# A change to a kernel

A Trainium2 kernel in Tile for eight cores. Each change is traced through the code before it is run; then its result is given, and at the end why.

## The inputs

From the reference program:

~~~python
D_MODEL = 1024
BATCH = 1
SEQ = 2048
DEPTH = 1
CHUNK = 64
Q_BLOCK = 128
MIX_WIDTH = D_MODEL
DIFF_WIDTH = MIX_WIDTH // 2
HGRN_WIDTH = MIX_WIDTH - DIFF_WIDTH
DIFF_HEAD_DIM = 64
DIFF_HEADS = DIFF_WIDTH // (2 * DIFF_HEAD_DIM)
HGRN_EXPAND = 128
HGRN_HEADS = HGRN_WIDTH // HGRN_EXPAND
HGRN_DK = HGRN_EXPAND
HGRN_DV = HGRN_WIDTH // HGRN_HEADS
D_FF = ((8 * D_MODEL + 3 * 256 - 1) // (3 * 256)) * 256
NORM_EPS = 1e-6
IN_WIDTHS = (
    2 * DIFF_HEADS * DIFF_HEAD_DIM,
    2 * DIFF_HEADS * DIFF_HEAD_DIM,
    DIFF_HEADS * 2 * DIFF_HEAD_DIM,
    HGRN_HEADS * HGRN_DK,
    HGRN_HEADS * HGRN_DK,
    HGRN_HEADS * HGRN_DV,
    HGRN_HEADS * HGRN_DV,
)
D_IN = sum(IN_WIDTHS)
SPLIT_POINTS = tuple(int(v) for v in np.cumsum(IN_WIDTHS)[:-1])
kernel_name = "hymba_diffattn_hgrn2_trunk"
_drawn_inputs = setup_float32
def setup_float32(seed: int = 0) -> dict:
    key = jax.random.key(0)
    ks = jax.random.split(key, 17)
    def normal(k, shape, scale):
        return jax.random.normal(k, shape, jnp.float32) * scale
    return {
        "x": normal(ks[0], (BATCH, SEQ, D_MODEL), 1.0),
        "attn_norm_g": 1.0 + normal(ks[1], (DEPTH, D_MODEL), 0.02),
        "w_in": normal(ks[2], (DEPTH, D_MODEL, D_IN), D_MODEL ** -0.5),
        "q_norm_g": 1.0 + normal(ks[3], (DEPTH, DIFF_HEAD_DIM), 0.02),
        "k_norm_g": 1.0 + normal(ks[4], (DEPTH, DIFF_HEAD_DIM), 0.02),
        "lambda_q1": normal(ks[5], (DEPTH, DIFF_HEAD_DIM), 0.1),
        "lambda_k1": normal(ks[6], (DEPTH, DIFF_HEAD_DIM), 0.1),
        "lambda_q2": normal(ks[7], (DEPTH, DIFF_HEAD_DIM), 0.1),
        "lambda_k2": normal(ks[8], (DEPTH, DIFF_HEAD_DIM), 0.1),
        "subln_g": 1.0 + normal(ks[9], (DEPTH, 2 * DIFF_HEAD_DIM), 0.02),
        "lower_bounds": normal(ks[10], (DEPTH, HGRN_HEADS * HGRN_DK), 0.1),
        "hgrn_norm_g": 1.0 + normal(ks[11], (DEPTH, HGRN_DV), 0.02),
        "w_out": normal(ks[12], (DEPTH, MIX_WIDTH, D_MODEL), MIX_WIDTH ** -0.5),
        "ffn_norm_g": 1.0 + normal(ks[13], (DEPTH, D_MODEL), 0.02),
        "w_gate": normal(ks[14], (DEPTH, D_MODEL, D_FF), D_MODEL ** -0.5),
        "w_up": normal(ks[15], (DEPTH, D_MODEL, D_FF), D_MODEL ** -0.5),
        "w_down": normal(ks[16], (DEPTH, D_FF, D_MODEL), D_FF ** -0.5),
    }
def setup_float32(seed=0):
    import zlib
    import numpy as np
    out = dict(_drawn_inputs(seed))
    spreads = {}
    factors = {'q_norm_g': 4.432,
     'k_norm_g': 5.52,
     'lambda_q1': 8.0,
     'lambda_k2': 2.952,
     'subln_g': 4.934,
     'hgrn_norm_g': 6.869,
     'ffn_norm_g': 4.325}
    for name, (base, spread) in spreads.items():
        noise = np.random.default_rng([zlib.crc32(name.encode()), seed]).standard_normal(out[name].shape)
        drawn = base * np.exp(spread * noise) if base else spread * noise
        out[name] = __import__('jax').numpy.asarray(drawn.astype(out[name].dtype))
    for name, factor in factors.items():
        out[name] = (out[name] * factor).astype(out[name].dtype)
    return out
def setup_inputs():
    return {k: jnp.asarray(v).astype(jnp.bfloat16) for k, v in setup_float32(0).items()}
~~~

## The kernel

This version passes the check below.

~~~python
import math
import numpy as np
import ml_dtypes
from concourse import mybir
import concourse.bass as bass
AF = mybir.ActivationFunctionType
ALU = mybir.AluOpType
AX = mybir.AxisListType
BF = mybir.dt.bfloat16
F16 = mybir.dt.float16
F32 = mybir.dt.float32
U16 = mybir.dt.uint16
EPS = 1e-6
BIG = 30000.0
GROUPS = [list(range(8))]
def input_shard_spec():
    return {"x": (None, ("core_a", "core_b", "hbm"), None)}
def _tables():
    s = np.arange(128)[:, None]
    t = np.arange(128)[None, :]
    def level(m):
        return (s // (2 * m) == t // (2 * m)) & (s % (2 * m) < m) & (t % (2 * m) >= m)
    lv = [level(64), level(32), level(16), level(8), (s // 8 == t // 8) & (s <= t)]
    m0 = lv[0].astype(ml_dtypes.bfloat16)
    mk = np.stack(lv[1:], 1).astype(np.uint16)
    ident = np.eye(128)
    blk = (s // 64 == t // 64).astype(np.float64)
    ka = np.zeros((8, 3, 2048), np.float16)
    qa = np.zeros((3, 1024), np.float16)
    b = (np.arange(2048) // 64) % 4
    a = (np.arange(1024) // 64) % 2
    for core in range(8):
        p = core % 2
        ka[core, 0] = 1.0
        for aa in range(2):
            ka[core, 1 + aa] = (b > 2 * p + aa)
    for aa in range(2):
        qa[1 + aa] = np.where(a == aa, -BIG, 0.0)
    wt = np.zeros((8, 72), np.float32)
    for core in range(8):
        for j in range(8):
            for i in range(8):
                wt[core, j * 8 + i] = 1.0 if j < i < core else 0.0
            wt[core, 64 + j] = 0.0 if j < core else 1.0e4
    u = np.uint16
    pk = np.concatenate([blk.astype(ml_dtypes.bfloat16).view(u), ident.astype(ml_dtypes.bfloat16).view(u),
                         (-ident).astype(np.float16).view(u), m0.view(u), mk.reshape(128, 512)], 1)
    ka = np.repeat(ka[:, :, None], 2, 2)
    qa = np.repeat(qa[:, None], 2, 1)
    return dict(idh=ident.astype(np.float16), pk=np.ascontiguousarray(pk), ka=ka, qa=qa, wt=wt)
def kernel(tc, ins, outs):
    nc = tc.nc
    out = outs[0]
    T = {k: nc.inline_tensor(v, name="tab_" + k) for k, v in _tables().items()}
    W_WO, W_WG, W_R1, W_T, W_R3, W_M = 0, 16384, 61440, 106496, 118784, 163840
    A_X, A_HT = W_M, W_M + 4096
    A_KA, A_QA, A_VA = W_M + 8192, W_M + 16384, W_M + 20480
    A_Z = W_M + 24640 + 32
    A_Z = (A_Z + 31) // 32 * 32
    A_MIX = A_HT
    with (
        tc.tile_pool(name="const", bufs=1) as cp,
        tc.tile_pool(name="small", bufs=4) as sp,
        tc.tile_pool(name="map", bufs=1) as mp,
        tc.tile_pool(name="ps", bufs=3, space=bass.MemoryType.PSUM) as pp,
        tc.tile_pool(name="ps2", bufs=5, space=bass.MemoryType.PSUM) as pp2,
    ):
        def mm(shape, dt=F32):
            return pp.tile(shape, dt, name="mm", tag="mm")
        def st(shape, dt=F32):
            return pp2.tile(shape, dt, name="st", tag="st")
        def dup(ap, n):
            return ap.unsqueeze(0).to_broadcast([n] + list(ap.shape))
        def dep(inst, on):
            tc.add_manual_dep(inst.ins, on.ins.name, mybir.DependencyInfo(mybir.DependencyClass.Sync, mybir.DependencyReason.DATA),
                              reason="queue order")
        def at(shape, dt, off, name):
            return mp.tile(shape, dt, name=name, offset=off)
        xt = at([128, 2, 1024], BF, A_X, "xt")
        xd = ins["x"][0].rearrange("(t p) d -> p t d", p=128)
        nc.sync.dma_start(out=xt[:, 0], in_=xd[:, 0])
        nc.sync.dma_start(out=xt[:, 1], in_=xd[:, 1])
        nc.scalar.preload_act_table_set("natural_log_exp_and_others")
        def cload(name, shape, dt, src, eng=None):
            t = cp.tile(shape, dt, name=name)
            (eng or nc.gpsimd).dma_start(out=t[:], in_=src)
            return t
        idh = cload("idh", [128, 128], F16, T["idh"][:], nc.scalar)
        ag = cload("ag", [128, 8], BF, ins["attn_norm_g"][0].rearrange("(k p) -> p k", p=128), nc.scalar)
        wid = ins["w_in"][0].rearrange("(k p) e -> p k e", p=128)
        NQ, NK, NV, NQR, NF, NI, NG = range(7)
        slot = {}
        order = [NK, NQ, NV, NF, NI, NQR, NG]
        for i, n in enumerate(order):
            w = at([128, 8, 512], BF, W_R1 + i * 8192, f"win{n}")
            nc.sync.dma_start(out=w[:, 0:4], in_=wid[:, 0:4, n * 512:(n + 1) * 512])
            nc.sync.dma_start(out=w[:, 4:8], in_=wid[:, 4:8, n * 512:(n + 1) * 512])
            slot[n] = w
        pk = cload("pk", [128, 1024], U16, T["pk"][:], nc.scalar)
        blk, idb, nidh, m0 = (pk[:, i * 128:(i + 1) * 128].bitcast(d) for i, d in enumerate([BF, BF, F16, BF]))
        mk = pk[:, 512:1024].rearrange("p (l n) -> p l n", l=4)
        qg = cp.tile([128, 1], BF, name="qg")
        kg = cp.tile([128, 1], BF, name="kg")
        for g, n in ((kg, "k_norm_g"), (qg, "q_norm_g")):
            for j in range(2):
                nc.gpsimd.dma_start(out=g[j * 64:j * 64 + 64, :], in_=ins[n][0].rearrange("(p o) -> p o", o=1))
        lamv = cp.tile([128, 4, 64], BF, name="lamv")
        for i, n in enumerate(["lambda_q1", "lambda_q2", "lambda_k1", "lambda_k2"]):
            nc.gpsimd.dma_start(out=lamv[:, i], in_=ins[n][0:1, :].to_broadcast([128, 64]))
        sg = cload("sg", [128, 1], BF, ins["subln_g"][0].rearrange("(p o) -> p o", o=1))
        hg = cload("hg", [128, 1], BF, ins["hgrn_norm_g"][0].rearrange("(p o) -> p o", o=1))
        fg = cload("fg", [128, 8], BF, ins["ffn_norm_g"][0].rearrange("(k p) -> p k", p=128))
        pid = nc.gpsimd.partition_id()
        wt = cp.tile([128, 72], F32, name="wt")
        nc.gpsimd.dma_start(out=wt[:], in_=T["wt"][bass.ds(pid, 1), :].to_broadcast([128, 72]))
        sil = []
        KA = at([67, 2, 2048], F16, A_KA, "KA")
        QA = at([67, 2, 1024], F16, A_QA, "QA")
        VA = at([128, 16, 130], BF, A_VA, "VA")
        nc.gpsimd.dma_start(out=KA[64:67], in_=T["ka"][bass.ds(pid, 1)].rearrange("o r j n -> (o r) j n"))
        nc.gpsimd.dma_start(out=QA[64:67], in_=T["qa"][:])
        eps64 = cp.tile([128, 1], F32, name="eps64")
        nc.vector.memset(eps64[:], 64 * EPS)
        eps = cp.tile([128, 1], F32, name="eps")
        nc.vector.memset(eps[:], EPS)
        onesb = cp.tile([128, 128], BF, name="onesb")
        nc.vector.memset(onesb[:], 1.0)
        zb = cp.tile([128, 512], BF, name="zb")
        nc.vector.memset(zb[:], 0.0)
        wp = st([128, 512])
        for _ in range(12):
            nc.tensor.matmul(wp[:], onesb[:], zb[:], start=True, stop=True)
        scm = cp.tile([128, 4, 256], BF, name="scm")
        nc.gpsimd.memset(scm[:], 1.0)
        nc.gpsimd.memset(scm[:, :, 0:1], 0.0)
        hT = at([128, 8, 256], F16, A_HT, "hT")
        for t in range(2):
            junk = at([128, 1024], BF, W_R3 + t * 2048, f"junk{t}")
            xn = at([128, 1024], F16, W_R3 + 4096 + t * 2048, f"xn{t}")
            ss = sp.tile([128, 1], F32, name="ss")
            nc.scalar.activation(junk[:], xt[:, t], AF.Square, accum_out=ss[:])
            ln = sp.tile([128, 1], F32, name="ln")
            nc.scalar.activation(ln[:], ss[:], AF.Ln, scale=1.0 / 1024, bias=eps[:])
            rs = sp.tile([128, 1], F32, name="rs")
            nc.scalar.activation(rs[:], ln[:], AF.Exp, scale=-0.5)
            nc.vector.tensor_scalar(xn[:], xt[:, t], rs[:], None, op0=ALU.mult)
            pt = mm([128, 8, 128], F16)
            for k in range(8):
                nc.tensor.transpose(pt[:, k], xn[:, k * 128:(k + 1) * 128], idh[:])
            hev = nc.vector.tensor_mul(hT[:, :, t * 128:(t + 1) * 128], pt[:],
                                       ag[:].unsqueeze(2).to_broadcast([128, 8, 128]))
        kgf = cp.tile([128, 1], F32, name="kgf")
        qgf = cp.tile([128, 1], F32, name="qgf")
        with tc.issue_after(hev.ins):
            nc.vector.tensor_copy(kgf[:], kg[:])
            nc.vector.tensor_copy(qgf[:], qg[:])
        def projT(n, half):
            ps = st([128, 2, 256])
            for m in range(2):
                c = (half * 2 + m) * 128
                for k in range(8):
                    nc.tensor.matmul(ps[:, m], slot[n][:, k, c:c + 128], hT[:, k], start=(k == 0), stop=(k == 7))
            return ps
        def projN(n, t):
            ps = st([128, 512])
            for k in range(8):
                nc.tensor.matmul(ps[:], hT[:, k, t * 128:(t + 1) * 128], slot[n][:, k], start=(k == 0), stop=(k == 7))
            return ps
        ksrc = at([128, 8, 256], F16, A_Z, "ksrc")
        qsrc = at([128, 8, 128], F16, A_Z + 4096, "qsrc")
        vsrc = at([128, 8, 2, 130], BF, A_Z + 6144, "vsrc")
        nc.gpsimd.memset(vsrc[:, :, :, 128:130], 1.0)
        def qknorm(n, half, gvec):
            ps = projT(n, half)
            o = W_R3 + 8192 + ((half + (0 if n == NK else 2)) % 2) * 6144
            sq = at([128, 2, 256], BF, o, f"sq{n}{half}")
            nc.scalar.activation(sq[:], ps[:], AF.Square)
            p2 = mm([128, 512])
            nc.tensor.matmul(p2[:], blk, sq[:].rearrange("p a b -> p (a b)"), start=True, stop=True)
            rt = at([128, 2, 256], F32, o + 2048, f"rt{n}{half}")
            rtf = rt[:].rearrange("p a b -> p (a b)")
            if n == NK:
                nc.scalar.activation(rtf, p2[:], AF.Ln, scale=1.0 / 64, bias=eps[:])
            else:
                nc.scalar.activation(rtf, p2[:], AF.Ln, bias=eps64[:])
            nc.scalar.activation(rtf, rtf, AF.Exp, scale=-0.5)
            return ps, rt
        for half in range(2):
            ps, rt = qknorm(NK, half, kgf)
            kv = ksrc[:].rearrange("p (h r) n -> p h r n", r=2)
            hs = slice(half * 2, half * 2 + 2)
            nc.vector.scalar_tensor_tensor(kv[:, hs, 0], ps[:], kgf[:], rt[:], op0=ALU.mult, op1=ALU.mult)
            nc.vector.tensor_copy(kv[:, hs, 1], kv[:, hs, 0])
        with tc.collective(replica_groups=GROUPS, shared_outs=[KA[0:64]], sems=1) as cc:
            incs = 0
            for j in range(2):
                incs += cc.remote_dma_broadcast_einops(KA[0:64, j].rearrange("p (r n) -> p r n", r=8), ksrc[j * 64:j * 64 + 64],
                                                       remote_sem=cc.sems[0], rearrange="R p S n -> S p R n")
            cc.wait_inc(cc.sems[0], incs, acquire=[KA[0:64]])
        for half in range(2):
            ps, rt = qknorm(NQ, half, qgf)
            qv = qsrc[:].rearrange("p (h r) n -> p h (r n)", r=2)
            nc.vector.scalar_tensor_tensor(qv[:, half * 2:half * 2 + 2], ps[:], qgf[:], rt[:], op0=ALU.mult, op1=ALU.mult)
        with tc.collective(replica_groups=GROUPS, shared_outs=[QA[0:64]], sems=1) as cc:
            incs = 0
            for j in range(2):
                incs += cc.remote_dma_broadcast_einops(QA[0:64, j].rearrange("p (r n) -> p r n", r=8), qsrc[j * 64:j * 64 + 64],
                                                       remote_sem=cc.sems[0], rearrange="R p S n -> S p R n")
            cc.wait_inc(cc.sems[0], incs, acquire=[QA[0:64]])
        for t in range(2):
            ps = projN(NV, t)
            vv = vsrc[:].rearrange("p (h r) j n -> p h r j n", r=2)
            nc.vector.tensor_copy(vv[:, :, 0, t, 0:128], ps[:].rearrange("p (h n) -> p h n", h=4))
            vcopy = nc.vector.tensor_copy(vv[:, :, 1, t, 0:128], vv[:, :, 0, t, 0:128]).ins
        with tc.collective(replica_groups=GROUPS, shared_outs=[VA[:]], sems=1) as cc:
            inc = cc.remote_dma_broadcast_einops(VA[:].rearrange("p (r j) n -> p r (j n)", r=8), vsrc[:].rearrange("p s j n -> p s (j n)"),
                                                 remote_sem=cc.sems[0], rearrange="R p S n -> S p R n")
            vsend = cc.last_trigger
            cc.wait_inc(cc.sems[0], inc, acquire=[VA[:]])
        with tc.issue_after(vcopy):
            lp = sp.tile([128, 2, 64], F32, name="lp", bufs=1)
            nc.vector.tensor_mul(lp[:], lamv[:, 0:2], lamv[:, 2:4])
            ls = sp.tile([128, 2], F32, name="ls")
            nc.vector.reduce_sum(ls[:], lp[:], axis=AX.X)
            le = sp.tile([128, 2], F32, name="le")
            nc.scalar.activation(le[:], ls[:], AF.Exp)
            nlam = cp.tile([128, 1], F32, name="nlam")
            lam_init = 0.8 - 0.6 * math.exp(-0.3 * 0)
            nc.vector.scalar_tensor_tensor(nlam[:], le[:, 1:2], -lam_init, le[:, 0:1], op0=ALU.add, op1=ALU.subtract)
            sgf = cp.tile([128, 1], F32, name="sgf")
            nc.vector.tensor_scalar(sgf[:], sg[:], 1.0 - lam_init, None, op0=ALU.mult)
            hgf = cp.tile([128, 1], F32, name="hgf")
            nc.vector.tensor_copy(hgf[:], hg[:])
        R = W_R3
        bc = at([128, 4, 256], F32, R, "bc")
        kh = at([128, 4, 256], BF, R + 20480, "kh")
        qh = at([128, 4, 256], BF, R + 22528, "qh")
        gT = at([128, 4, 256], BF, R + 24576, "gT")
        vh = at([128, 2, 512], BF, R + 26624, "vh")
        def fl(t):
            return t[:].rearrange("p a b -> p (a b)")
        fa = at([128, 4, 256], F32, R + 28672, "fa")
        fb = at([128, 4, 256], F32, R + 32768, "fb")
        for half in range(2):
            ps = projT(NF, half)
            nc.vector.tensor_scalar_max(fa[:, half * 2:half * 2 + 2], ps[:], -16.0)
        nc.scalar.activation(fb[:], fa[:], AF.Exp, scale=-1.0)
        nc.scalar.activation(fb[:], fb[:], AF.Ln, bias=1.0)
        nc.vector.tensor_tensor_scan(fl(bc), fl(scm), fl(fb), 0.0, op0=ALU.mult, op1=ALU.add)
        nc.gpsimd.tensor_add(fa[:], fa[:], fb[:])
        nc.scalar.activation(kh[:], fa[:], AF.Exp, scale=-1.0)
        for t in range(2):
            ps = projN(NI, t)
            nc.vector.tensor_copy(vh[:, t], ps[:])
        def silu(n, dst):
            for half in range(2):
                ps = projT(n, half)
                hs = slice(half * 2, half * 2 + 2)
                o = R + 36864 + (half % 2) * 4096
                c = at([128, 2, 256], F32, o, f"slc{n}{half}")
                e = at([128, 2, 256], F32, o + 2048, f"sle{n}{half}")
                nc.vector.tensor_scalar_max(c[:], ps[:], -40.0)
                nc.scalar.activation(e[:], c[:], AF.Exp, scale=-1.0)
                nc.scalar.activation(e[:], e[:], AF.Ln, bias=1.0)
                nc.scalar.activation(e[:], e[:], AF.Exp, scale=-1.0)
                nc.gpsimd.tensor_mul(dst[:, hs], c[:], e[:])
        silu(NQR, qh)
        silu(NG, gT)
        chain = []
        def wload(dst, src, after=None):
            d = nc.sync.dma_start(out=dst, in_=src)
            if len(chain) >= 2:
                dep(d, chain[-2])
            if after is not None:
                dep(d, after)
            chain.append(d)
        wo = at([128, 8, 1024], BF, W_WO, "wo")
        wod = ins["w_out"][0].rearrange("(k p) e -> p k e", p=128)
        for k in range(0, 8, 2):
            wload(wo[:, k:k + 2], wod[:, k:k + 2], after=vsend if k == 0 else None)
        wg = at([128, 8, 2816], BF, W_WG, "wg")
        wgd = ins["w_gate"][0].rearrange("(k p) e -> p k e", p=128)
        for k in range(8):
            for hf in range(2):
                wload(wg[:, k, hf * 1408:(hf + 1) * 1408], wgd[:, k, hf * 1408:(hf + 1) * 1408])
        Dl = at([128, 4, 256], F32, R + 28672, "Dl")
        nc.vector.tensor_sub(Dl[:], bc[:], bc[:, :, 255:256].to_broadcast([128, 4, 256]))
        El = at([128, 4, 256], BF, R + 4096, "El")
        nc.scalar.activation(El[:], Dl[:], AF.Exp)
        kl = at([128, 4, 256], BF, R + 6144, "kl")
        nc.vector.tensor_mul(kl[:], kh[:], El[:])
        pt = mm([128, 2, 4, 128], BF)
        for t in range(2):
            for h in range(4):
                nc.tensor.transpose(pt[:, t, h], kl[:, h, t * 128:(t + 1) * 128], idb)
        kt = at([128, 2, 4, 128], BF, R + 8192, "kt")
        nc.vector.tensor_copy(kt[:], pt[:])
        pu = mm([128, 4, 128])
        for h in range(4):
            for t in range(2):
                nc.tensor.matmul(pu[:, h], kt[:, t, h], vh[:, t, h * 128:(h + 1) * 128], start=(t == 0), stop=(t == 1))
        us = at([128, 520], U16, R + 10240, "us")
        nc.scalar.copy(us[:, 0:512].bitcast(BF), pu[:].rearrange("p a b -> p (a b)"))
        nc.vector.tensor_copy(us[:, 512:520].bitcast(F32), bc[:, :, 255])
        UG = at([128, 8, 520], U16, A_Z, "UG")
        with tc.collective(replica_groups=GROUPS, shared_outs=[UG[:]], sems=1) as cc:
            inc = cc.remote_dma_broadcast_einops(UG[:], us[:], remote_sem=cc.sems[0], repeat="R p f -> S p R f")
            cc.wait_inc(cc.sems[0], inc, acquire=[UG[:]])
        mixT = at([128, 8, 256], BF, A_MIX, "mixT")
        wu = at([128, 8, 2816], BF, W_R1, "wu")
        wud = ins["w_up"][0].rearrange("(k p) e -> p k e", p=128)
        for k in range(8):
            for hf in range(2):
                wload(wu[:, k, hf * 1408:(hf + 1) * 1408], wud[:, k, hf * 1408:(hf + 1) * 1408])
        odT = at([128, 8, 128], BF, W_T + 8192, "odT")
        NP = [0]
        def pass1(c):
            n = 256 * (c + 1)
            qc = slice(c * 128, (c + 1) * 128)
            parts = (n + 511) // 512
            mh = sp.tile([128, 2], F16, name="mh")
            mpt = sp.tile([128, 2, 4], F32, name="mpt") if parts > 1 else None
            for pi in range(parts):
                k0 = pi * 512
                kn = min(512, n - k0)
                for j in range(2):
                    S = st([128, 512])
                    last = k0 + kn == n
                    spans = [(0, kn, 65)] if not last else ([(0, 256, 65)] if kn == 512 else []) + [(kn - 256, 256, 67)]
                    for o, w, kk in spans:
                        nc.tensor.matmul(S[:, o:o + w], QA[0:kk, j, qc], KA[0:kk, j, k0 + o:k0 + o + w], start=True, stop=True)
                    dst = mh[:, j:j + 1] if parts == 1 else mpt[:, j, pi:pi + 1]
                    nc.vector.reduce_max(dst, S[:, 0:kn], axis=AX.X)
            if parts > 1:
                nc.vector.reduce_max(mh[:], mpt[:, :, 0:parts], axis=AX.X)
            pm = mm([128, 2, 128])
            for j in range(2):
                nc.tensor.matmul(pm[64:65, j], mh[:, j:j + 1], nidh, start=True, stop=True)
            nc.scalar.copy(QA[64:65, :, qc], pm[64:65])
        def pass2(c):
            nk = 2 * (c + 1)
            qc = slice(c * 128, (c + 1) * 128)
            po = mm([128, 2, 256])
            for k0 in range(0, nk, 4):
                kn = min(4, nk - k0)
                for j in range(2):
                    S = st([128, 4, 128])
                    P = at([128, 4, 128], BF, W_T + (NP[0] % 8) * 1024, f"P{c}{j}{k0}")
                    NP[0] += 1
                    for k in range(kn):
                        kb = k0 + k
                        kk = 67 if kb >= nk - 2 else 65
                        nc.tensor.matmul(S[:, k], KA[0:kk, j, kb * 128:(kb + 1) * 128], QA[0:kk, j, qc], start=True, stop=True)
                    nc.scalar.activation(P[:, 0:kn], S[:, 0:kn], AF.Exp)
                    for k in range(kn):
                        kb = k0 + k
                        nc.tensor.matmul(po[:, j, 0:130], P[:, k], VA[:, kb], start=(kb == 0 and j == 0), stop=(kb == nk - 1 and j == 1))
            r = sp.tile([128, 2], F32, name="r")
            nc.vector.reciprocal(r[:], po[:, :, 128])
            c1 = sp.tile([128, 1], F32, name="c1")
            nc.vector.tensor_mul(c1[:], r[:, 1:2], nlam[:])
            o0 = sp.tile([128, 128], F32, name="o0", bufs=2)
            nc.scalar.mul(o0[:], po[:, 0, 0:128], r[:, 0:1])
            od = sp.tile([128, 128], F32, name="od", bufs=2)
            nc.vector.scalar_tensor_tensor(od[:], po[:, 1, 0:128], c1[:], o0[:], op0=ALU.mult, op1=ALU.add)
            jk = sp.tile([128, 128], BF, name="jk", bufs=2)
            ss = sp.tile([128, 1], F32, name="ss2")
            nc.scalar.activation(jk[:], od[:], AF.Square, accum_out=ss[:])
            ln = sp.tile([128, 1], F32, name="ln2")
            nc.scalar.activation(ln[:], ss[:], AF.Ln, scale=1.0 / 128, bias=eps[:])
            rs = sp.tile([128, 1], F32, name="rs2")
            nc.scalar.activation(rs[:], ln[:], AF.Exp, scale=-0.5)
            on = sp.tile([128, 128], BF, name="on", bufs=2)
            nc.vector.tensor_scalar(on[:], od[:], rs[:], None, op0=ALU.mult)
            pt = mm([128, 128], BF)
            nc.tensor.transpose(pt[:], on[:], idb)
            nc.vector.tensor_scalar(odT[:, c], pt[:], sgf[:], None, op0=ALU.mult)
        corder = [7, 6, 5, 4, 3, 2, 1, 0]
        pass1(corder[0])
        pass1(corder[1])
        for i, c in enumerate(corder):
            pass2(c)
            if i + 2 < 8:
                pass1(corder[i + 2])
        qb = at([128, 4, 256], BF, R + 18432, "qb")
        Eb = at([128, 4, 256], BF, R + 12288, "Eb")
        nc.scalar.activation(Eb[:], bc[:], AF.Exp, scale=-1.0)
        nc.vector.tensor_mul(qb[:], qh[:], Eb[:])
        KL = [at([128, 1024], BF, R + 4096 + i * 4096, f"KL{i}") for i in range(2)]
        QL = [at([128, 1024], BF, R + 6144 + i * 4096, f"QL{i}") for i in range(2)]
        sc0 = at([128, 4, 256], BF, R + 14336, "sc0")
        sc1 = at([128, 4, 128], BF, R + 16384, "sc1")
        sct = [sc0[:, :, 0:128], sc1[:]]
        def level(li, m):
            nb = 1024 // (2 * m) if m > 4 else 128
            w = 1024 // nb
            b3 = fl(bc).rearrange("p (n w) -> p n w", n=nb)
            D = at([128, nb, w], F32, R + 28672 + (li % 2) * 4096, f"D{li}")
            E = at([128, nb, w], BF, R + 36864 + (li % 2) * 4096, f"E{li}")
            kv, qv, kh3, qh3 = (fl2.rearrange("p (n w) -> p n w", n=nb) for fl2 in (KL[li % 2][:], QL[li % 2][:], fl(kh), fl(qh)))
            if m > 4:
                lo, up = slice(0, m), slice(m, 2 * m)
                rf = b3[:, :, m - 1:m].to_broadcast([128, nb, m])
                nc.gpsimd.tensor_sub(D[:, :, lo], b3[:, :, lo], rf)
                nc.gpsimd.tensor_sub(D[:, :, up], rf, b3[:, :, up])
                nc.scalar.activation(E[:], D[:], AF.Exp)
                nc.vector.tensor_mul(kv[:, :, lo], kh3[:, :, lo], E[:, :, lo])
                nc.vector.tensor_mul(qv[:, :, up], qh3[:, :, up], E[:, :, up])
            else:
                E2 = at([128, nb, w], BF, R + 36864 + 2048 + (li % 2) * 4096, f"F{li}")
                nc.gpsimd.tensor_sub(D[:], b3, b3[:, :, 3:4].to_broadcast([128, nb, w]))
                nc.scalar.activation(E[:], D[:], AF.Exp)
                nc.scalar.activation(E2[:], D[:], AF.Exp, scale=-1.0)
                nc.vector.tensor_mul(kv, kh3, E[:])
                nc.vector.tensor_mul(qv, qh3, E2[:])
            return (x[:].rearrange("p (h n) -> p h n", h=4) for x in (KL[li % 2], QL[li % 2]))
        for i in range(2):
            nc.gpsimd.memset(sct[i], 0.0)
        for li, m in ((0, 4), (1, 128), (2, 8)):
            K4, Q4 = level(li, m)
            if m == 128:
                ps = mm([128, 4, 128])
                for h in range(4):
                    nc.tensor.matmul(ps[:, h], K4[:, h, 0:128], Q4[:, h, 128:256], start=True, stop=True)
                nc.scalar.copy(sc0[:, :, 128:256], ps[:])
                continue
            for t in range(2):
                ps = mm([128, 4, 128])
                for h in range(4):
                    nc.tensor.matmul(ps[:, h], K4[:, h, t * 128:(t + 1) * 128], Q4[:, h, t * 128:(t + 1) * 128], start=True, stop=True)
                nc.vector.copy_predicated(sct[t], mk[:, {4: 3, 8: 2}[m]].unsqueeze(1).to_broadcast([128, 4, 128]), ps[:])
        for li, m in ((3, 64), (4, 32), (5, 16)):
            K4, Q4 = level(li, m)
            for t in range(2):
                ps = mm([128, 4, 128])
                for b0 in range(0, 128, 2 * m):
                    for h in range(4):
                        o = t * 128 + b0
                        nc.tensor.matmul(ps[b0:b0 + m, h, 0:m], K4[:, h, o:o + m], Q4[:, h, o + m:o + 2 * m], start=True, stop=True)
                for b0 in range(0, 128, 2 * m):
                    nc.scalar.copy(sct[t][b0:b0 + m, :, b0 + m:b0 + 2 * m], ps[b0:b0 + m, :, 0:m])
        pr = sp.tile([128, 4, 8, 8], F32, name="pr", bufs=1)
        Bv = UG[:, :, 512:520].bitcast(F32).rearrange("p i h -> p h i")
        for h in range(4):
            nc.gpsimd.tensor_mul(pr[:, h], Bv[:, h].unsqueeze(1).to_broadcast([128, 8, 8]),
                                 wt[:, 0:64].rearrange("p (j i) -> p j i", j=8))
        sm = sp.tile([128, 4, 8], F32, name="sm", bufs=1)
        nc.vector.reduce_sum(sm[:], pr[:], axis=AX.X)
        nc.vector.tensor_add(sm[:], sm[:], wt[:, 64:72].unsqueeze(1).to_broadcast([128, 4, 8]))
        wj = sp.tile([128, 4, 8], F32, name="wj", bufs=1)
        nc.scalar.activation(wj[:], sm[:], AF.Exp, scale=-1.0)
        uw = at([128, 7, 4, 128], BF, R + 28672, "uw")
        psS = mm([128, 512])
        for j in range(7):
            nc.gpsimd.tensor_mul(uw[:, j], UG[:, j, 0:512].bitcast(BF).rearrange("p (h n) -> p h n", h=4),
                                 wj[:, :, j:j + 1].to_broadcast([128, 4, 128]))
        for j in range(7):
            nc.tensor.matmul(psS[:], idb, uw[:, j].rearrange("p h n -> p (h n)"), start=(j == 0), stop=(j == 6))
        S_in = at([128, 4, 128], BF, R + 17408, "S_in")
        nc.scalar.copy(S_in[:].rearrange("p h n -> p (h n)"), psS[:])
        for hp in range(2):
            po = mm([128, 2, 256])
            for hh in range(2):
                h = hp * 2 + hh
                nc.tensor.matmul(po[:, hh], vh[:, 0, h * 128:(h + 1) * 128], sc0[:, h], start=True, stop=False)
                nc.tensor.matmul(po[:, hh, 128:256], vh[:, 1, h * 128:(h + 1) * 128], sc1[:, h], start=False, stop=False)
                nc.tensor.matmul(po[:, hh], S_in[:, h], qb[:, h], start=False, stop=True)
            sq = at([128, 2, 256], BF, R + 36864 + hp * 4096, f"osq{hp}")
            nc.scalar.activation(sq[:], po[:], AF.Square)
            p2 = mm([128, 512])
            nc.tensor.matmul(p2[:], onesb[:], sq[:].rearrange("p a b -> p (a b)"), start=True, stop=True)
            rt = at([128, 2, 256], F32, R + 36864 + 1024 + hp * 4096, f"ort{hp}")
            rtf = rt[:].rearrange("p a b -> p (a b)")
            nc.scalar.activation(rtf, p2[:], AF.Ln, scale=1.0 / 128, bias=eps[:])
            nc.scalar.activation(rtf, rtf, AF.Exp, scale=-0.5)
            nc.gpsimd.tensor_mul(rt[:], rt[:], gT[:, hp * 2:hp * 2 + 2])
            nc.vector.scalar_tensor_tensor(mixT[:, 4 + hp * 2:6 + hp * 2], po[:], hgf[:], rt[:], op0=ALU.mult, op1=ALU.mult)
        with tc.collective(replica_groups=GROUPS, shared_outs=[mixT[:, 0:4]], sems=1) as cc:
            inc = cc.remote_dma_broadcast_einops(mixT[:, 0:4].rearrange("p h (r n) -> p (h r) n", r=2), odT[:],
                                                 remote_sem=cc.sems[0], rearrange="R p S n -> S p R n")
            cc.wait_inc(cc.sems[0], inc, acquire=[mixT[:, 0:4]])
        wd = at([128, 22, 1024], BF, W_R3, "wd")
        wdd = ins["w_down"][0].rearrange("(k p) e -> p k e", p=128)
        for k in range(0, 22, 2):
            wload(wd[:, k:k + 2], wdd[:, k:k + 2])
        x1 = at([128, 2, 1024], F32, A_Z, "x1")
        h2T = at([128, 2, 8, 128], BF, A_KA + 11264, "h2T")
        S4 = [[st([128, 512]) for hf in range(2)] for t in range(2)]
        def wout(t, ks):
            for hf in range(2):
                for k in ks:
                    nc.tensor.matmul(S4[t][hf][:], mixT[:, k, t * 128:(t + 1) * 128], wo[:, k, hf * 512:(hf + 1) * 512],
                                     start=(k == 4), stop=(k == 3))
        wout(0, range(4, 8))
        wout(1, range(4, 8))
        for t in range(2):
            wout(t, range(4))
            for hf in range(2):
                nc.vector.tensor_add(x1[:, t, hf * 512:(hf + 1) * 512], S4[t][hf][:], xt[:, t, hf * 512:(hf + 1) * 512])
            junk = at([128, 1024], BF, W_T + t * 2048, f"junkf{t}")
            ss = sp.tile([128, 2], F32, name="ssf")
            for hf in range(2):
                hs = slice(hf * 512, (hf + 1) * 512)
                nc.scalar.activation(junk[:, hs], x1[:, t, hs], AF.Square, accum_out=ss[:, hf:hf + 1])
            s2 = sp.tile([128, 1], F32, name="s2f")
            nc.vector.tensor_add(s2[:], ss[:, 0:1], ss[:, 1:2])
            ln = sp.tile([128, 1], F32, name="ln")
            nc.scalar.activation(ln[:], s2[:], AF.Ln, scale=1.0 / 1024, bias=eps[:])
            rs = sp.tile([128, 1], F32, name="rs")
            nc.scalar.activation(rs[:], ln[:], AF.Exp, scale=-0.5)
            xn = at([128, 1024], BF, W_T + 4096 + t * 2048, f"xnf{t}")
            pt = mm([128, 8, 128], BF)
            for hf in range(2):
                hs = slice(hf * 512, (hf + 1) * 512)
                nc.vector.tensor_scalar(xn[:, hs], x1[:, t, hs], rs[:], None, op0=ALU.mult)
                for k in range(hf * 4, hf * 4 + 4):
                    nc.tensor.transpose(pt[:, k], xn[:, k * 128:(k + 1) * 128], idb)
            nc.vector.tensor_mul(h2T[:, t], pt[:], fg[:].unsqueeze(2).to_broadcast([128, 8, 128]))
        outv = out[0].rearrange("(r t p) c -> t p r c", r=8, t=2)
        for t in range(2):
            ff = at([128, 22, 128], BF, A_KA + t * 5632, f"ff{t}")
            for f0 in range(0, 22, 4):
                fn = min(4, 22 - f0)
                pg = st([128, 4, 128])
                pu = st([128, 4, 128])
                for f in range(fn):
                    fc = slice((f0 + f) * 128, (f0 + f + 1) * 128)
                    for k in range(8):
                        nc.tensor.matmul(pg[:, f], wg[:, k, fc], h2T[:, t, k], start=(k == 0), stop=(k == 7))
                for f in range(fn):
                    fc = slice((f0 + f) * 128, (f0 + f + 1) * 128)
                    for k in range(8):
                        nc.tensor.matmul(pu[:, f], wu[:, k, fc], h2T[:, t, k], start=(k == 0), stop=(k == 7))
                sl = at([128, 4, 128], BF, W_T + 8192 + (f0 // 4 % 2) * 1024, f"sl{t}{f0}")
                nc.scalar.activation(sl[:, 0:fn], pg[:, 0:fn], AF.Silu)
                nc.vector.tensor_mul(ff[:, f0:f0 + fn], pu[:, 0:fn], sl[:, 0:fn])
            cuts = [0, 512, 1024] if t == 0 else [0, 384, 768, 1024]
            for i, (c0, c1) in enumerate(zip(cuts, cuts[1:])):
                w = c1 - c0
                S = mm([128, 512])
                for f in range(22):
                    nc.tensor.matmul(S[:, 0:w], ff[:, f], wd[:, f, c0:c1], start=(f == 0), stop=(f == 21))
                y = at([128, 512], BF, W_T + 10240 + i % 2 * 1024, f"y{t}{i}")
                nc.vector.tensor_add(y[:, 0:w], S[:, 0:w], x1[:, t, c0:c1])
                ev = at([128, 8, w], BF, W_WO + i % 2 * 8192, f"ev{t}{i}")
                with tc.collective(replica_groups=GROUPS, shared_outs=[ev[:]], sems=1) as cc:
                    inc = cc.remote_dma_broadcast_einops(ev[:], y[:, 0:w], remote_sem=cc.sems[0], repeat="R p f -> S p R f")
                    cc.wait_inc(cc.sems[0], inc, acquire=[ev[:]])
                nc.sync.dma_start(out=outv[t][:, :, c0:c1], in_=ev[:])
~~~

## The check

Each version is built for the chip and then run in the instruction-level simulator with its race detector on. The run must end, and the outputs must be finite and agree with the reference within bounds. A version can fail by a data race, a semaphore race, a deadlock, NaN or inf, wrong values, a read of memory that it has not written, or a refusal by the build. The simulator fills memory that was never written with NaN and refuses most reads of bytes that still belong to an earlier tile. Tile gives a tile its slot at its first write; tiles of one tag take their slots in the order in which the code first writes them, while other ready work may be reordered; a deadlock over slots is found when the kernel is built. The race detector takes semaphore waits and drains, with what follows from them, as order. Queue order serves between TensorE's matmuls and transposes, except in the row-tile case below; on another engine it does not order a compute instruction's write after an earlier compute instruction's read, whatever the distance. It also counts as data races, when nothing orders them, two engines on one PSUM bank and 32-partition quadrant, reads included; two matmuls from different row tiles of one tiling mode into one bank and quadrant; and two Pool instructions in which different Q7 cores both read or both write the same 16 partitions, the cores being counted from each operand's start partition. A wait on an engine's compute instruction covers its earlier compute instructions. Most reads of SBUF or PSUM bytes last written under another tensor's name are refused, padding included.

## Change 1, to the kernel above

~~~diff
--- before.py
+++ after.py
@@ -62,20 +62,24 @@
         tc.tile_pool(name="const", bufs=1) as cp,
         tc.tile_pool(name="small", bufs=4) as sp,
         tc.tile_pool(name="map", bufs=1) as mp,
-        tc.tile_pool(name="ps", bufs=3, space=bass.MemoryType.PSUM) as pp,
-        tc.tile_pool(name="ps2", bufs=5, space=bass.MemoryType.PSUM) as pp2,
+        tc.tile_pool(name="ps", bufs=1, space=bass.MemoryType.PSUM) as pp,
     ):
-        def mm(shape, dt=F32):
-            return pp.tile(shape, dt, name="mm", tag="mm")
-        def st(shape, dt=F32):
-            return pp2.tile(shape, dt, name="st", tag="st")
-        def dup(ap, n):
-            return ap.unsqueeze(0).to_broadcast([n] + list(ap.shape))
+        def ring(tag, bufs):
+            return lambda shape, dt=F32: pp.tile(shape, dt, name=tag, tag=tag, bufs=bufs)
+        st, po_, mm, hg_ = ring("st", 4), ring("po", 2), ring("mm", 1), ring("hg", 1)
         def dep(inst, on):
             tc.add_manual_dep(inst.ins, on.ins.name, mybir.DependencyInfo(mybir.DependencyClass.Sync, mybir.DependencyReason.DATA),
                               reason="queue order")
         def at(shape, dt, off, name):
             return mp.tile(shape, dt, name=name, offset=off)
+        chain = []
+        def wload(dst, src, after=None):
+            d = nc.sync.dma_start(out=dst, in_=src)
+            if len(chain) >= 3:
+                dep(d, chain[-3])
+            if after is not None:
+                dep(d, after)
+            chain.append(d)
         xt = at([128, 2, 1024], BF, A_X, "xt")
         xd = ins["x"][0].rearrange("(t p) d -> p t d", p=128)
         nc.sync.dma_start(out=xt[:, 0], in_=xd[:, 0])
@@ -93,8 +97,8 @@
         order = [NK, NQ, NV, NF, NI, NQR, NG]
         for i, n in enumerate(order):
             w = at([128, 8, 512], BF, W_R1 + i * 8192, f"win{n}")
-            nc.sync.dma_start(out=w[:, 0:4], in_=wid[:, 0:4, n * 512:(n + 1) * 512])
-            nc.sync.dma_start(out=w[:, 4:8], in_=wid[:, 4:8, n * 512:(n + 1) * 512])
+            for hf in range(2):
+                wload(w[:, hf * 4:hf * 4 + 4], wid[:, hf * 4:hf * 4 + 4, n * 512:(n + 1) * 512])
             slot[n] = w
         pk = cload("pk", [128, 1024], U16, T["pk"][:], nc.scalar)
         blk, idb, nidh, m0 = (pk[:, i * 128:(i + 1) * 128].bitcast(d) for i, d in enumerate([BF, BF, F16, BF]))
@@ -144,7 +148,7 @@
             rs = sp.tile([128, 1], F32, name="rs")
             nc.scalar.activation(rs[:], ln[:], AF.Exp, scale=-0.5)
             nc.vector.tensor_scalar(xn[:], xt[:, t], rs[:], None, op0=ALU.mult)
-            pt = mm([128, 8, 128], F16)
+            pt = po_([128, 8, 128], F16)
             for k in range(8):
                 nc.tensor.transpose(pt[:, k], xn[:, k * 128:(k + 1) * 128], idh[:])
             hev = nc.vector.tensor_mul(hT[:, :, t * 128:(t + 1) * 128], pt[:],
@@ -175,7 +179,7 @@
             o = W_R3 + 8192 + ((half + (0 if n == NK else 2)) % 2) * 6144
             sq = at([128, 2, 256], BF, o, f"sq{n}{half}")
             nc.scalar.activation(sq[:], ps[:], AF.Square)
-            p2 = mm([128, 512])
+            p2 = po_([128, 512])
             nc.tensor.matmul(p2[:], blk, sq[:].rearrange("p a b -> p (a b)"), start=True, stop=True)
             rt = at([128, 2, 256], F32, o + 2048, f"rt{n}{half}")
             rtf = rt[:].rearrange("p a b -> p (a b)")
@@ -191,32 +195,29 @@
             hs = slice(half * 2, half * 2 + 2)
             nc.vector.scalar_tensor_tensor(kv[:, hs, 0], ps[:], kgf[:], rt[:], op0=ALU.mult, op1=ALU.mult)
             nc.vector.tensor_copy(kv[:, hs, 1], kv[:, hs, 0])
-        with tc.collective(replica_groups=GROUPS, shared_outs=[KA[0:64]], sems=1) as cc:
-            incs = 0
-            for j in range(2):
-                incs += cc.remote_dma_broadcast_einops(KA[0:64, j].rearrange("p (r n) -> p r n", r=8), ksrc[j * 64:j * 64 + 64],
-                                                       remote_sem=cc.sems[0], rearrange="R p S n -> S p R n")
-            cc.wait_inc(cc.sems[0], incs, acquire=[KA[0:64]])
         for half in range(2):
             ps, rt = qknorm(NQ, half, qgf)
             qv = qsrc[:].rearrange("p (h r) n -> p h (r n)", r=2)
             nc.vector.scalar_tensor_tensor(qv[:, half * 2:half * 2 + 2], ps[:], qgf[:], rt[:], op0=ALU.mult, op1=ALU.mult)
-        with tc.collective(replica_groups=GROUPS, shared_outs=[QA[0:64]], sems=1) as cc:
-            incs = 0
-            for j in range(2):
-                incs += cc.remote_dma_broadcast_einops(QA[0:64, j].rearrange("p (r n) -> p r n", r=8), qsrc[j * 64:j * 64 + 64],
-                                                       remote_sem=cc.sems[0], rearrange="R p S n -> S p R n")
-            cc.wait_inc(cc.sems[0], incs, acquire=[QA[0:64]])
         for t in range(2):
             ps = projN(NV, t)
             vv = vsrc[:].rearrange("p (h r) j n -> p h r j n", r=2)
             nc.vector.tensor_copy(vv[:, :, 0, t, 0:128], ps[:].rearrange("p (h n) -> p h n", h=4))
             vcopy = nc.vector.tensor_copy(vv[:, :, 1, t, 0:128], vv[:, :, 0, t, 0:128]).ins
-        with tc.collective(replica_groups=GROUPS, shared_outs=[VA[:]], sems=1) as cc:
-            inc = cc.remote_dma_broadcast_einops(VA[:].rearrange("p (r j) n -> p r (j n)", r=8), vsrc[:].rearrange("p s j n -> p s (j n)"),
-                                                 remote_sem=cc.sems[0], rearrange="R p S n -> S p R n")
+        with tc.collective(replica_groups=GROUPS, shared_outs=[KA[0:64], QA[0:64], VA[:]], sems=3) as cc:
+            ki = qi = 0
+            for j in range(2):
+                ki += cc.remote_dma_broadcast_einops(KA[0:64, j].rearrange("p (r n) -> p r n", r=8), ksrc[j * 64:j * 64 + 64],
+                                                     remote_sem=cc.sems[0], rearrange="R p S n -> S p R n")
+            for j in range(2):
+                qi += cc.remote_dma_broadcast_einops(QA[0:64, j].rearrange("p (r n) -> p r n", r=8), qsrc[j * 64:j * 64 + 64],
+                                                     remote_sem=cc.sems[1], rearrange="R p S n -> S p R n")
+            vi = cc.remote_dma_broadcast_einops(VA[:].rearrange("p (r j) n -> p r (j n)", r=8), vsrc[:].rearrange("p s j n -> p s (j n)"),
+                                                remote_sem=cc.sems[2], rearrange="R p S n -> S p R n")
             vsend = cc.last_trigger
-            cc.wait_inc(cc.sems[0], inc, acquire=[VA[:]])
+            cc.wait_inc(cc.sems[0], ki, acquire=[KA[0:64]])
+            cc.wait_inc(cc.sems[1], qi, acquire=[QA[0:64]])
+            cc.wait_inc(cc.sems[2], vi, acquire=[VA[:]])
         with tc.issue_after(vcopy):
             lp = sp.tile([128, 2, 64], F32, name="lp", bufs=1)
             nc.vector.tensor_mul(lp[:], lamv[:, 0:2], lamv[:, 2:4])
@@ -266,14 +267,6 @@
                 nc.gpsimd.tensor_mul(dst[:, hs], c[:], e[:])
         silu(NQR, qh)
         silu(NG, gT)
-        chain = []
-        def wload(dst, src, after=None):
-            d = nc.sync.dma_start(out=dst, in_=src)
-            if len(chain) >= 2:
-                dep(d, chain[-2])
-            if after is not None:
-                dep(d, after)
-            chain.append(d)
         wo = at([128, 8, 1024], BF, W_WO, "wo")
         wod = ins["w_out"][0].rearrange("(k p) e -> p k e", p=128)
         for k in range(0, 8, 2):
@@ -289,13 +282,13 @@
         nc.scalar.activation(El[:], Dl[:], AF.Exp)
         kl = at([128, 4, 256], BF, R + 6144, "kl")
         nc.vector.tensor_mul(kl[:], kh[:], El[:])
-        pt = mm([128, 2, 4, 128], BF)
+        pt = hg_([128, 2, 4, 128], BF)
         for t in range(2):
             for h in range(4):
                 nc.tensor.transpose(pt[:, t, h], kl[:, h, t * 128:(t + 1) * 128], idb)
         kt = at([128, 2, 4, 128], BF, R + 8192, "kt")
         nc.vector.tensor_copy(kt[:], pt[:])
-        pu = mm([128, 4, 128])
+        pu = hg_([128, 4, 128])
         for h in range(4):
             for t in range(2):
                 nc.tensor.matmul(pu[:, h], kt[:, t, h], vh[:, t, h * 128:(h + 1) * 128], start=(t == 0), stop=(t == 1))
@@ -340,7 +333,7 @@
         def pass2(c):
             nk = 2 * (c + 1)
             qc = slice(c * 128, (c + 1) * 128)
-            po = mm([128, 2, 256])
+            po = po_([128, 2, 256])
             for k0 in range(0, nk, 4):
                 kn = min(4, nk - k0)
                 for j in range(2):
@@ -419,20 +412,20 @@
         for li, m in ((0, 4), (1, 128), (2, 8)):
             K4, Q4 = level(li, m)
             if m == 128:
-                ps = mm([128, 4, 128])
+                ps = hg_([128, 4, 128])
                 for h in range(4):
                     nc.tensor.matmul(ps[:, h], K4[:, h, 0:128], Q4[:, h, 128:256], start=True, stop=True)
                 nc.scalar.copy(sc0[:, :, 128:256], ps[:])
                 continue
             for t in range(2):
-                ps = mm([128, 4, 128])
+                ps = hg_([128, 4, 128])
                 for h in range(4):
                     nc.tensor.matmul(ps[:, h], K4[:, h, t * 128:(t + 1) * 128], Q4[:, h, t * 128:(t + 1) * 128], start=True, stop=True)
                 nc.vector.copy_predicated(sct[t], mk[:, {4: 3, 8: 2}[m]].unsqueeze(1).to_broadcast([128, 4, 128]), ps[:])
         for li, m in ((3, 64), (4, 32), (5, 16)):
             K4, Q4 = level(li, m)
             for t in range(2):
-                ps = mm([128, 4, 128])
+                ps = hg_([128, 4, 128])
                 for b0 in range(0, 128, 2 * m):
                     for h in range(4):
                         o = t * 128 + b0
@@ -450,7 +443,7 @@
         wj = sp.tile([128, 4, 8], F32, name="wj", bufs=1)
         nc.scalar.activation(wj[:], sm[:], AF.Exp, scale=-1.0)
         uw = at([128, 7, 4, 128], BF, R + 28672, "uw")
-        psS = mm([128, 512])
+        psS = hg_([128, 512])
         for j in range(7):
             nc.gpsimd.tensor_mul(uw[:, j], UG[:, j, 0:512].bitcast(BF).rearrange("p (h n) -> p h n", h=4),
                                  wj[:, :, j:j + 1].to_broadcast([128, 4, 128]))
@@ -459,7 +452,7 @@
         S_in = at([128, 4, 128], BF, R + 17408, "S_in")
         nc.scalar.copy(S_in[:].rearrange("p h n -> p (h n)"), psS[:])
         for hp in range(2):
-            po = mm([128, 2, 256])
+            po = hg_([128, 2, 256])
             for hh in range(2):
                 h = hp * 2 + hh
                 nc.tensor.matmul(po[:, hh], vh[:, 0, h * 128:(h + 1) * 128], sc0[:, h], start=True, stop=False)
@@ -509,7 +502,7 @@
             rs = sp.tile([128, 1], F32, name="rs")
             nc.scalar.activation(rs[:], ln[:], AF.Exp, scale=-0.5)
             xn = at([128, 1024], BF, W_T + 4096 + t * 2048, f"xnf{t}")
-            pt = mm([128, 8, 128], BF)
+            pt = po_([128, 8, 128], BF)
             for hf in range(2):
                 hs = slice(hf * 512, (hf + 1) * 512)
                 nc.vector.tensor_scalar(xn[:, hs], x1[:, t, hs], rs[:], None, op0=ALU.mult)
@@ -537,7 +530,7 @@
             cuts = [0, 512, 1024] if t == 0 else [0, 384, 768, 1024]
             for i, (c0, c1) in enumerate(zip(cuts, cuts[1:])):
                 w = c1 - c0
-                S = mm([128, 512])
+                S = po_([128, 512])
                 for f in range(22):
                     nc.tensor.matmul(S[:, 0:w], ff[:, f], wd[:, f, c0:c1], start=(f == 0), stop=(f == 21))
                 y = at([128, 512], BF, W_T + 10240 + i % 2 * 1024, f"y{t}{i}")
~~~

### Trace

1. Hunks in order.
- Pools: `ps` (3 banks) and `ps2` (5 banks) become one pool with four tags, `ring("st", 4), ring("po", 2), ring("mm", 1), ring("hg", 1)`. `dup` goes. `wload` and `chain` move up, with depth 3 in place of 2.
- Win loads: 14 half loads now go through `wload`.
- Norm transposes `pt` and `p2` of `qknorm`: tag `po`.
- Three collectives (K, Q, V) become one with `sems=3`, placed after the V copies.
- HGRN `pt`, `pu`, level `ps`, `psS` and the output `po`: tag `hg`.
- `po` in `pass2`, `pt` of the FFN norm and `S` of the down projection: tag `po`.
- Unchanged on `mm`: `pm`, `pt` of `pass2`, `p2` of the HGRN output.

2. Space and names. Banks: 4+2+1+1 = 8, and the Trainium skill's PSUM page gives 8 banks of 2 KiB per partition. The largest tiles are [128,512] F32 and [128,8,128] in a 2-byte type, each 2048 bytes, one bank. `bufs=` on a tile call already occurs at `sp.tile([128, 2, 64], F32, name="lp", bufs=1)`. `dup` and `pp2` have no remaining caller. `po_` and `hg_` do not shadow the local `po` or the gain tile `hg`. `wload` needs `nc`, `dep` and `chain`, defined above it. Names are in order.

3. Win chain by hand. Entries 0, 1, 2 carry no dep, since `len(chain) >= 3` is false. Entry 3 waits for 0, and entry 13 (second half of NG) waits for 10. The first `wo` load is entry 14: it waits for 11 and for `vsend`. Every `chain[-3]` target is an earlier DMA on the same issuing queue, so the chain itself has no backward edge. Does `vsend` need something that SP issues later? The V send needs `vsrc`, from `projN(NV, t)`, whose weights are entries 4 and 5. All of these precede entry 14. Dropping from depth 2 to 3 only removes order between weight loads with disjoint destinations (`wg[:, k, hf*1408...]`, `wu[:, k, ...]`). Reuse of W_R1 by `wu` is ordered by the releases of the win tiles, not by the chain. No cycle here.

4. Ring `po`, opening part. First writes: `pt` t=0, `pt` t=1, then `p2` for NK half 0. The last needs slot 0 back, which is free after `hev` of t=0 has read `pt`. `p2` NK half 1 needs slot 1. Each `p2` is read by a single `Ln`. Meanwhile `ps` holds one `st` slot until `scalar_tensor_tensor`, and that needs `rt` and the gain (`kgf` or `qgf`). Two live `st` tiles at most are needed, of four.

5. Ring `mm`, one bank. Order of first writes: `pm` of c=7, `pm` of 6, `pt` of 7, `pm` of 5, `pt` of 6, ..., `pm` of 0, `pt` of 1 with no `pm` after, `pt` of 0, then the two `p2`. Question: can a holder wait for a later tile of the tag? `pm` is released by `nc.scalar.copy(QA[64:65, :, qc], pm[64:65])`, which, besides the matmuls that write `pm`, waits only for earlier accesses of those QA columns. `pass1` of c reads only `QA[0:65]` of its own `qc`, already done before `mh` exists. `pt` is released by the write to `odT[:, c]`. Neither needs another `mm` tile. `pm` of 5 comes after `pt` of 7 in both code and ring, and `pt` of 7 needs `po`, P and `nlam`, none of which depends on `pm` of 5. One slot suffices, only slower.

6. Ring `st` in attention. `pass1(7)`: n=2048, four parts by two j, eight S tiles, each released by one `reduce_max`. `pass2(7)`: nk=16, four k0 by two j, eight S tiles, each released by `Exp` into P. P rotates over eight places at W_T; the ninth P waits for a matmul into `po` to finish. `po` of a third `pass2` waits for the first one's `reciprocal`, `mul` and `scalar_tensor_tensor`. All waits point back in code order. The last c=0 has nk=2 and one k0.

7. Ring `hg`, one bank. `pt` (kl transposes) is released by the copy to `kt`; `pu`'s matmuls read `kt`, so `pu` follows it anyway. `pu` is released by `nc.scalar.copy(us...)`. Level tiles: li=0 t=0, t=1, then li=1, li=2 t=0, t=1, then six more for li 3..5, each read only by its own copies. `psS` is released by the copy to `S_in`. `po` hp=0 lives until `mixT` is written, which needs `p2` on `mm`; `po` hp=1 waits behind it. Does `mm` in turn need `hg`? Every `mm` tile before `p2` belongs to attention, which reads no level result. No crossing cycle.

8. Early HGRN work. With its own bank, the level work may now run during attention. Fixed-offset places such as KL1 (R+8192) over `kt` and QL1 (R+10240) over `us` are overlaps that Tile orders by release: QL1 waits until the `us` send has read it. D of li=0 lies over `Dl`, whose reader is the `El` activation, earlier.

9. `st` at the end. `S4` takes all four slots. Between its first and last use the loop allocates only `pt = po_(...)`, not `st`. The first `pg` waits for the `x1` adds of t=0, which need `wout(0, range(4))`, earlier PE work. Four is exactly enough. Later `pg` and `pu` use two, and `S` rotates over two `po` banks.

10. PSUM bits and banks. `pass2`'s `start=(kb == 0 and j == 0)` clears the whole bank once; j=1 at kb=0 then overwrites where bits are clear, as the Trainium skill's PSUM page describes. This is independent of which bank the tag gives. The HGRN `po` starts hh=1 after hh=0 has stopped. Transposes overwrite, with even counts. ACT and DVE both read `po` in `pass2` (`mul`, `reciprocal`); Tile serializes a same-bank pair within a tile. A bank passing between tiles goes through release. Level 3..5 outputs differ in column tile only, with all 128 rows contracted, so the row-tile rule is not touched.

11. Merged collective. Sends: K j=0,1 raise `sems[0]` and sum into `ki`; Q j=0,1 raise `sems[1]` into `qi`; V raises `sems[2]` into `vi`. Each semaphore has one wait for its complete sum, so no wait can be met by another's increments. `acquire` names KA, QA, VA with its own semaphore. All sends precede all waits on each core, so no core holds a peer's data behind its own wait. Are the receive areas free? KA ends at A_KA+8192, QA at +12288, VA at +16448; these bytes have no earlier tile, and `KA[64:67]` is on disjoint partitions. `vsrc` columns 128:130 come from the memset, 0:128 from the copies.

12. UG at A_Z overlies ksrc, qsrc and vsrc. Its remote writers need the sends' reads finished; `UG` in `shared_outs` puts this on the releases of the three sources. How the release counts a send's local completion lies in unseen builder lines.

13. Weighing. No slot cycle, bank overrun, mixed semaphore or unwritten read follows from the printed lines. The riskiest new access is the read of KA, QA and VA after one shared collective, closed by `cc.wait_inc(cc.sems[0], ki, acquire=[KA[0:64]])` and its two siblings. The next is the exact fit of `S4` in four `st` slots, closed by `pt = po_([128, 8, 128], BF)`. The forecast is a pass.

Verdict before the run: it passes the check (chance of passing: 83 in 100).

### Result

The version passed the check.

## Why change 1 passed

A near version deadlocked:

~~~text
concourse.bass_interp.DeadlockException: Deadlock detected!
Tile hg_1574 (needed by I-1575, InstMatmult from kernel.py::464) is waiting for a slot of tag 'hg' (without tag= or offset=, a tile's tag is its name) of pool 'ps' (bufs=1); all of that tag's slots are held by hg_1565.
Tile ev00_2109 (needed by I-2110, InstRemoteDMABroadcastHostgenTriggerAnt from kernel.py::539) is waiting for a slot of tag 'offset=0 bytes=8192 bufs=1 align_bytes=32' of pool 'map' (bufs=1); live tiles on the bytes of that tag's free slots: wo_545.
If the tiles on a line above must be live at the same time, raise bufs= for their tag or give some of them another tag.
[cut]
~~~

From that version to this one:

~~~diff
--- before.py
+++ after.py
@@ -461,5 +461,5 @@
             sq = at([128, 2, 256], BF, R + 36864 + hp * 4096, f"osq{hp}")
             nc.scalar.activation(sq[:], po[:], AF.Square)
-            p2 = hg_([128, 512])
+            p2 = mm([128, 512])
             nc.tensor.matmul(p2[:], onesb[:], sq[:].rearrange("p a b -> p (a b)"), start=True, stop=True)
             rt = at([128, 2, 256], F32, R + 36864 + 1024 + hp * 4096, f"ort{hp}")
~~~

The easiest place to break is the one-bank tag `hg`, which now also carries the HGRN output `po = hg_([128, 2, 256])`. That tile stays live until `scalar_tensor_tensor` writes `mixT` from `po[:]`, and that instruction needs `rt`, which is computed from `p2`. So `p2` must find a bank while `po` still holds the only `hg` bank. The line that allows it is `p2 = mm([128, 512])`: for the first `hp` its predecessors on `mm` are attention tiles, and those read no HGRN result; for the second it is the first `p2`, which only its `Ln` reads.

The near version had `p2 = hg_([128, 512])`. Its message says `hg_1574`, needed by I-1575, waits for a slot of `hg` (bufs=1) held by `hg_1565`. I-1575 is the matmul into `p2`; `hg_1565` is `po` of the first `hp`, the tile of the tag just before it, with six matmuls, `sq` and one activation between the two ids. Here `p2` waits for `po` and `po` for the consumer of `p2`. The `ev00_2109` line looks like a consequence: `wo_545` is freed only after `wout`, which needs `mixT`.

The rule comes from the message: tiles that must be live together need enough slots in their tag, or another tag. The kernel before the change used three-slot `mm` for both.

On a chip. No chip run of this version is shown, and a pass in the simulator leaves that open.

The trace in hindsight. The decisive step is 7: it holds `po` on `hg` until `mixT` is written, puts `p2` on `mm`, and finds that earlier `mm` tiles read no level result. Step 13 ranks other places above this one.

Step 5 is false in "reads only `QA[0:65]`": the last 256 columns of each `pass1` use `kk` 67, so rows 0 to 66 are read; the ring argument survives.

Step 11 leans on "All sends precede all waits", but `cc.wait_inc` by default executes nothing and holds no engine; this core's later accesses of the `acquire` buffers wait.

Step 12 rested on left-out builder lines. The pass settles that doubt, and the exact fit of `S4`, for the check only.

To carry over. When PSUM tiles are split into tags with one slot each, check for every tile whether its last reader depends on a later tile of the same tag; such a pair needs two slots or two tags.
